# A change to a kernel

A Trainium2 kernel in Tile for eight cores. Each change is traced through the code before it is run; then its result is given, and at the end why.

## The inputs

From the reference program:

~~~python
D_MODEL = 1024
BATCH = 1
SEQ = 256
DEPTH = 2
GRID_W = 64
CTX_LEN = 256
N_MIXERS = 3
N_MOD = 6
EPS = 1e-6
S5_GROUP = 16
S5_GROUPS = D_MODEL // S5_GROUP
S5_STATE = 64
N_DIRS = 2
DT_MIN = 1e-3
DT_MAX = 1e-1
POOL_WINDOWS = (2, 4, 8, 16)
POOL_GROUPS = len(POOL_WINDOWS)
POOL_WIDTH = D_MODEL // POOL_GROUPS
FNET_GROUPS = 4
FNET_WIDTH = D_MODEL // FNET_GROUPS
D_FF = 2816
N_EXPERTS = 8
TOP_K = 2
D_FF_EXPERT = 3584
N_S5_LAYERS = (DEPTH - 1) // N_MIXERS + 1
N_POOL_LAYERS = (DEPTH - 2) // N_MIXERS + 1
N_FNET_LAYERS = (DEPTH - 3) // N_MIXERS + 1
N_DENSE_LAYERS = (DEPTH + 1) // 2
N_MOE_LAYERS = DEPTH // 2
kernel_name = "hybrid_s5_pool_fourier_moe_dit"
~~~

The reference program's inputs, by name, type and shape, before any split over the cores:

~~~text
x: bfloat16 [1, 256, 1024]
c: bfloat16 [1, 1024]
ctx: bfloat16 [1, 256, 1024]
c_ctx: bfloat16 [1024]
ada_w: bfloat16 [2, 1024, 6144]
ada_b: bfloat16 [2, 6144]
norm_mix: bfloat16 [2, 1024]
norm_ffn: bfloat16 [2, 1024]
norm_final: bfloat16 [1024]
s5_lambda_re: bfloat16 [1, 2, 64, 64]
s5_lambda_im: bfloat16 [1, 2, 64, 64]
s5_log_step: bfloat16 [1, 2, 64]
s5_b_re: bfloat16 [1, 2, 64, 64, 16]
s5_b_im: bfloat16 [1, 2, 64, 64, 16]
s5_c_re: bfloat16 [1, 2, 64, 16, 64]
s5_c_im: bfloat16 [1, 2, 64, 16, 64]
s5_d: bfloat16 [1, 1024]
s5_glu_w: bfloat16 [1, 1024, 1024]
s5_glu_b: bfloat16 [1, 1024]
pool_w: bfloat16 [1, 4, 256, 256]
pool_b: bfloat16 [1, 1024]
pool_scale: bfloat16 [1, 1024]
fnet_w: bfloat16 [0, 1024, 1024]
fnet_b: bfloat16 [0, 1024]
ffn_w_gate: bfloat16 [1, 1024, 2816]
ffn_w_up: bfloat16 [1, 1024, 2816]
ffn_w_down: bfloat16 [1, 2816, 1024]
moe_router: bfloat16 [1, 1024, 8]
moe_w_gate: bfloat16 [1, 8, 1024, 3584]
moe_w_up: bfloat16 [1, 8, 1024, 3584]
moe_w_down: bfloat16 [1, 8, 3584, 1024]
~~~

## The kernel

This version passes the check below. Parts that the changes do not touch are left out, as marked.

~~~python
import contextlib
import numpy as np
import ml_dtypes
import concourse.bass as bass
from concourse import mybir
DBG = None
BF = mybir.dt.bfloat16
F32 = mybir.dt.float32
ALU = mybir.AluOpType
ACTF = mybir.ActivationFunctionType
S3 = ("core_a", "core_b", "hbm")
EPS = 1e-6
def input_shard_spec():
    g = (None, None, S3)
    return {
        "s5_lambda_re": g + (None,),
        "s5_lambda_im": g + (None,),
        "s5_log_step": g,
        "s5_b_re": g + (None, None),
        "s5_b_im": g + (None, None),
        "s5_c_re": g + (None, None),
        "s5_c_im": g + (None, None),
        "s5_d": (None, S3),
        "s5_glu_w": (None, None, S3),
        "s5_glu_b": (None, S3),
        "ffn_w_gate": (None, None, S3),
        "ffn_w_up": (None, None, S3),
        "ffn_w_down": (None, S3, None),
        "moe_w_gate": (None, ("core_a", "core_b"), None, "hbm"),
        "moe_w_up": (None, ("core_a", "core_b"), None, "hbm"),
        "moe_w_down": (None, ("core_a", "core_b"), "hbm", None),
    }
def _consts():
    kk = np.tile(np.concatenate([7.0 - np.arange(8), [1.0, 8.0, 0.5], 8.0 * np.arange(64)]), (128, 1))
    kk[64:, 0:8] = np.arange(8)
    f32 = np.ascontiguousarray(kk.astype(np.float32))
    iota = np.tile(np.arange(256), (128, 1))
# ... lines 38 to 65 left out
def kernel(tc, ins, outs):
    nc = tc.nc
    V, A, PL, T, SP = nc.vector, nc.scalar, nc.gpsimd, nc.tensor, nc.sync
    out = outs[0]
    dep = mybir.DependencyInfo(mybir.DependencyClass.Sync, mybir.DependencyReason.DATA)
    def after(i, m):
        tc.add_manual_dep(i.ins, m.ins.name, dep, reason="pace")
        return i
    def dump(name, ap):
        if DBG is None:
            return
        t = nc.dram_tensor("dbg_" + name, list(ap.shape), ap.dtype, kind="Internal")
        DBG[name] = "dbg_" + name
        SP.dma_start(out=t[:] if len(ap.shape) == 1 else t[:], in_=ap)
    pid_sp = SP.partition_id()
    pid_v = V.partition_id()
    pid_p = PL.partition_id()
    cb_np, cs_np = _consts()
    cb_d = nc.inline_tensor(cb_np, name="cst_bf16")
    m4_d = nc.inline_tensor(np.ascontiguousarray(np.tile(np.eye(32), (4, 4)).astype(np.float32)), name="cst_m4")
    cs_d = nc.inline_tensor(cs_np, name="cst_shift")
    with (
        tc.sbuf_pool(name="P", bufs=1) as P,
        tc.sbuf_pool(name="RB", bufs=1) as RBP,
        tc.sbuf_pool(name="C", bufs=1) as C,
        tc.sbuf_pool(name="R", bufs=1) as R,
        tc.psum_pool(name="PSA", bufs=4) as PSA,
        tc.psum_pool(name="PSB", bufs=2) as PSB,
    ):
        def psa(shape=(128, 512), dt=F32):
            return PSA.tile(list(shape), dt, name="pa", tag="pa")
        def psb(shape=(128, 1024), dt=F32):
            return PSB.tile(list(shape), dt, name="pb", tag="pb")
        cur = {"A": 57344, "B": 114688, "G": 43008, "W": 28672}
        def ralloc(reg, shape, dt, name):
            n = int(np.prod(shape[1:])) * (4 if dt == F32 else 2)
            t = R.tile(list(shape), dt, name=name, tag=name, offset=cur[reg])
            cur[reg] += (n + 31) // 32 * 32
            lim = {"A": 114688, "B": 172032, "G": 57344, "W": 43008}[reg]
            assert cur[reg] <= lim, (name, cur[reg])
            return t
        def ct(shape, dt, name, off):
            return C.tile(list(shape), dt, name=name, tag=name, offset=off)
        def pt(shape, dt, name):
            return P.tile(list(shape), dt, name=name, tag=name)
        RB0 = RBP.tile([128, 2048], BF, name="RB0")
        RB1 = RBP.tile([128, 2048], BF, name="RB1")
        adag = RBP.tile([128, 8, 18], F32, name="adag")
        cball = pt([128, 1432], BF, "cb")
        kk = cball[:, 0:150].bitcast(F32)
        cb = cball[:, 152:1432]
        iota = cb[:, 1024:1280]
        ident = cb[:, 0:128]
        sel = cb[:, 128:256].rearrange("p (s c) -> p s c", s=2)
        poolm = cb[:, 256:768].rearrange("p (w c) -> p w c", w=4)
        tri = cb[:, 768:896]
        ones = cb[:, 896:1024]
        es = contextlib.ExitStack()
        cc = es.enter_context(tc.collective(replica_groups=[list(range(8))], shared_outs=[RB0[:], RB1[:], adag[:]], sems=13))
        def ag(dst, src, i, pat, rearr=False):
            kw = {"rearrange": pat} if rearr else {"repeat": pat}
            inc = cc.remote_dma_broadcast_einops(dst, src, remote_sem=cc.sems[i], **kw)
            return cc.wait_inc(cc.sems[i], inc, acquire=[dst])
        ccol = pt([128, 2, 8], BF, "ccol")
        lam = ralloc("G", [8, 2, 128], BF, "lam")
        lst = pt([8, 2], BF, "lst")
        dcolb = pt([128, 1], BF, "dcolb")
        Bsb = ralloc("G", [128, 2, 8, 16], BF, "Bsb")
        Csb = ralloc("G", [128, 2, 128], BF, "Csb")
        epsc = pt([128, 1], F32, "epsc")
        V.memset(epsc[:], EPS)
        mhalf = pt([128, 1], F32, "mhalf")
        V.memset(mhalf[:], -0.5)
        dum2 = pt([128, 1], F32, "dum2")
        zz = pt([128, 128], BF, "zz")
        V.memset(zz[:], 0.0)
        SP.dma_start(out=lst[:], in_=ins["s5_log_step"][0].rearrange("d g -> g d"))
        SP.dma_start(out=lam[:, 0, :].rearrange("g (d p) -> g d p", d=2), in_=ins["s5_lambda_re"][0].rearrange("d g p -> g d p"))
        SP.dma_start(out=lam[:, 1, :].rearrange("g (d p) -> g d p", d=2), in_=ins["s5_lambda_im"][0].rearrange("d g p -> g d p"))
        A.dma_start(out=cball[:, 0:280], in_=cb_d[:, 0:280])
        A.activation(dum2[:], mhalf[:], ACTF.Exp)
        SP.dma_start(out=ccol[:, 0, :], in_=ins["c_ctx"][:].rearrange("(p k) -> p k", k=8))
        SP.dma_start(out=ccol[:, 1, :], in_=ins["c"][0].rearrange("(p k) -> p k", k=8))
        X = ralloc("B", [128, 4, 1024], BF, "X")
        for d in range(2):
            for i, n in enumerate(("s5_b_re", "s5_b_im")):
                SP.dma_start(out=Bsb[64 * d : 64 * d + 64, i], in_=ins[n][0, d].rearrange("g p h -> p g h"))
        SP.dma_start(out=X[64:128], in_=ins["x"][0].rearrange("(p s) n -> p s n", s=4))
        for i, n in enumerate(("s5_c_re", "s5_c_im")):
            SP.dma_start(out=Csb[:, i, :].rearrange("q (d p) -> q d p", d=2), in_=ins[n][0].rearrange("d g h p -> (g h) d p"))
        wm = ralloc("A", [128, 8, 2, 128], BF, "wm")
        awv = [ins["ada_w"][l].rearrange("(p k) n -> p k n", k=8) for l in range(2)]
        SP.dma_start(out=wm[:, :, 0, :], in_=awv[0][:, :, bass.ds(pid_sp * 128, 128)])
        rowt = pt([1, 3, 128], BF, "rowt")
        SP.dma_start(out=rowt[:, 0, :], in_=ins["ada_b"][0:1, bass.ds(pid_sp * 128, 128)])
        SP.dma_start(out=rowt[:, 1, :], in_=ins["ada_b"][0:1, bass.ds(pid_sp * 128 + 1024, 128)])
        SP.dma_start(out=rowt[:, 2, :], in_=ins["norm_mix"][0:1, bass.ds(pid_sp * 128, 128)])
        SP.dma_start(out=wm[:, :, 1, :], in_=awv[0][:, :, bass.ds(pid_sp * 128 + 1024, 128)])
        SP.dma_start(out=cb[:, 128:1024], in_=cb_d[:, 280:1176])
        csh = ralloc("B", [128, 480], BF, "csh")
        SP.dma_start(out=dcolb[:], in_=ins["s5_d"][0].rearrange("(p o) -> p o", o=1))
        AN = (4, 5)
        awb = [ralloc("A", [128, 8, 128 * AN[l]], BF, "awb%d" % l) for l in range(2)]
        cur["A"] += 6144
        vr = ralloc("G", [50, 128], BF, "vr")
        def lawb(l, h):
            SP.dma_start(out=awb[l][:, 4 * h : 4 * h + 4], in_=awv[l][:, 4 * h : 4 * h + 4, bass.ds(pid_sp * (128 * AN[l]) + (6144 - 1024 * AN[l]), 128 * AN[l])])
        def lvb(l):
            SP.dma_start(out=vr[41 + 4 * l : 45 + 5 * l], in_=ins["ada_b"][l, bass.ds(pid_sp * (128 * AN[l]) + (6144 - 1024 * AN[l]), 128 * AN[l])].rearrange("(t p) -> t p", p=128))
        lawb(0, 0)
        lvb(0)
        lvb(1)
        SP.dma_start(out=vr[0:8], in_=ins["norm_mix"][1].rearrange("(k p) -> k p", p=128))
        lawb(0, 1)
        SP.dma_start(out=vr[8:24], in_=ins["norm_ffn"][:].rearrange("l (k p) -> (l k) p", p=128))
        SP.dma_start(out=vr[24:32], in_=ins["pool_b"][0].rearrange("(k p) -> k p", p=128))
        SP.dma_start(out=vr[32:40], in_=ins["pool_scale"][0].rearrange("(k p) -> k p", p=128))
        SP.dma_start(out=vr[40:41], in_=ins["s5_glu_b"][:])
# ... lines 184 to 186 left out
        SP.dma_start(out=gluw[:], in_=ins["s5_glu_w"][0].rearrange("(k p) n -> p k n", p=128))
# ... lines 188 to 190 left out
        SP.dma_start(out=wfg[:], in_=ins["ffn_w_gate"][0].rearrange("(k p) n -> p k n", p=128))
        SP.dma_start(out=wfu[:], in_=ins["ffn_w_up"][0].rearrange("(k p) n -> p k n", p=128))
        poolw = pt([128, 8, 256], BF, "poolw")
        SP.dma_start(out=wfd[:, 0:2], in_=ins["ffn_w_down"][0, 0:256].rearrange("(k p) n -> p k n", p=128))
        SP.dma_start(out=wfd[0:96, 2], in_=ins["ffn_w_down"][0, 256:352])
# ... lines 196 to 200 left out
        def load_gu(i, up, qs, m=None):
            wl, src, base, nm = (wu, usrc, 57344, "wu%d") if up else (wg, gsrc, 0, "wg%d")
            if wl[i] is None:
                wl[i] = R.tile([128, 8, 896], BF, name=nm % i, tag=nm % i, offset=base + 14336 * i)
            t = wl[i]
            for a_, b_ in qs:
                d_ = SP.dma_start(out=t[:, a_:b_], in_=src[i // 2][:, a_:b_, 896 * (i % 2) : 896 * (i % 2) + 896])
                if m is not None:
                    after(d_, m)
        FULL = ((0, 4), (4, 8))
        def load_d(p):
            t = R.tile([128, 28, 256], BF, name="wd%d" % p, tag="wd%d" % p, offset=114688 + 14336 * p)
            for a_, b_ in ((0, 14), (14, 28)) if p < 3 else ((0, 14), (14, 21), (21, 28)):
                SP.dma_start(out=t[:, a_:b_], in_=dsrc[a_ // 14][:, a_ % 14 : a_ % 14 + b_ - a_, 256 * p : 256 * p + 256])
            wd[p] = t
        def rsq(dst, src, n, shape, E_=PL):
            E_.tensor_scalar(dst, src, 1.0 / n, EPS, ALU.mult, ALU.add)
            PL.tensor_tensor(dst, dst, mhalf[:].to_broadcast(shape), ALU.pow)
        def warm(n, al=psa):
            wt_ = al()
            for _ in range(n):
                T.matmul(wt_[:, 0:512], ident, cb[:, 0:512], start=True, stop=True)
        ms = contextlib.ExitStack()
        ms.enter_context(tc.manual_schedule(engines={mybir.EngineType.PE, mybir.EngineType.Activation, mybir.EngineType.DVE, mybir.EngineType.SP, mybir.EngineType.Pool}))
        zi_ = ralloc("G", [128, 384], BF, "zi_")
        osel = pt([128, 2, 32], BF, "osel")
        PL.memset(zi_[:], 0.0)
        PL.dma_start(out=X[0:64], in_=ins["ctx"][0].rearrange("(p s) n -> p s n", s=4))
        PL.tensor_copy(zi_[:, 128:256], ident)
        PL.tensor_copy(osel[:, 0], zi_[:, bass.ds(pid_p * 32 + 128, 32)])
        PL.tensor_copy(osel[:, 1], zi_[:, bass.ds(pid_p * 32, 32)])
        lstb = ralloc("G", [8, 128], BF, "lstb")
        V.tensor_copy(lstb[:].rearrange("g (d p) -> g d p", d=2), lst[:].unsqueeze(2).to_broadcast([8, 2, 64]))
        pl_ = psa((128, 24), BF)
        for i, s in enumerate((lam[:, 0, :], lam[:, 1, :], lstb[:])):
            T.transpose(pl_[:, 8 * i : 8 * i + 8], s, ident[0:8, 0:8])
        lt = pt([128, 24], F32, "lt")
        V.tensor_copy(lt[:], pl_[:])
        lre, lim = lt[:, 0:8], lt[:, 8:16]
        sm = ralloc("G", [128, 16, 8], F32, "sm")
        _n = [0]
        def small():
            _n[0] += 1
            return sm[:, _n[0] - 1, :]
        step = small()
        A.activation(step, lt[:, 16:24], ACTF.Exp)
        a_, yb = small(), small()
        V.tensor_tensor(a_, lre, step, ALU.mult)
        V.scalar_tensor_tensor(yb, lim, 1.0 / (2 * np.pi), step, ALU.mult, ALU.mult)
        E = ralloc("G", [128, 8, 10], F32, "E")
        V.tensor_tensor(E[:], a_.unsqueeze(2).to_broadcast([128, 8, 10]), kk[:, 0:10].unsqueeze(1).to_broadcast([128, 8, 10]), ALU.mult)
        A.activation(E[:], E[:], ACTF.Exp)
        th = small()
        A.activation(th, a_, ACTF.Tanh, scale=0.5)
        sct = pt([128, 2, 8], F32, "sct")
        A.activation(sct[:], ccol[:], ACTF.Tanh, scale=0.5)
        MG = 12582912.0
        TPI = 6.283185
        ph = ralloc("A", [128, 2, 8, 64], F32, "ph")
        pr = ralloc("A", [128, 2, 8, 64], F32, "pr")
        phs = ralloc("G", [128, 2, 8, 11], F32, "phs")
        prs = ralloc("G", [128, 2, 8, 11], F32, "prs")
        def phase(E_, ph_, pr_, k0, k1):
            n = k1 - k0
            E_.tensor_tensor(ph_[:, 0], yb.unsqueeze(2).to_broadcast([128, 8, n]), kk[:, k0:k1].unsqueeze(1).to_broadcast([128, 8, n]), ALU.mult)
            E_.tensor_scalar(ph_[:, 1], ph_[:, 0], 0.25, None, ALU.add)
            E_.tensor_scalar(pr_[:], ph_[:], MG, -MG, ALU.add, ALU.add)
            E_.tensor_tensor(ph_[:], ph_[:], pr_[:], ALU.subtract)
        phase(V, phs, prs, 0, 11)
        V.memset(csh[:], 0.0)
        V.tensor_copy(csh[:, 112:240], ident)
        with nc.allow_low_precision("sums of at most one nonzero term"):
            V.tensor_reduce(csh[:, 464:480], ident.rearrange("p (a b) -> p b a", b=16), mybir.AxisListType.X, ALU.add)
        sc2 = pt([128, 2, 8], F32, "sc2")
        V.scalar_tensor_tensor(sc2[:], sct[:], 1.0, ccol[:], ALU.add, ALU.mult)
        sch = pt([128, 2, 8], BF, "sch")
        V.tensor_scalar(sch[:], sc2[:], 0.5, None, ALU.mult)
        scb = sch[:, 1]
        em1, t0 = small(), small()
        V.tensor_scalar(t0, th, -1.0, 1.0, ALU.mult, ALU.add)
        V.reciprocal(t0, t0)
        V.scalar_tensor_tensor(em1, th, 2.0, t0, ALU.mult, ALU.mult)
        nr, t1, t2, t3, t4, l2, kr, ki = [small() for _ in range(8)]
        V.tensor_tensor(l2, lre, lre, ALU.mult)
        V.tensor_tensor(t3, lim, lim, ALU.mult)
        V.tensor_tensor(l2, l2, t3, ALU.add)
        V.reciprocal(l2, l2)
        tr = ralloc("G", [128, 2, 8, 11], F32, "tr")
        A.activation(tr[:].rearrange("p a g k -> p (a g k)"), phs[:].rearrange("p a g k -> p (a g k)"), ACTF.Sin, scale=TPI)
        PW = ralloc("G", [128, 2, 8, 9], F32, "PW")
        V.tensor_tensor(PW[:, 0], E[:, :, 0:9], tr[:, 1, :, 0:9], ALU.mult)
        V.tensor_tensor(PW[:, 1], E[:, :, 0:9], tr[:, 0, :, 0:9], ALU.mult)
        Px = ralloc("A", [128, 2, 8, 8, 16], BF, "Px")
        for i in range(2):
            A.activation(Px[:, i], PW[:, i, :, 0:8].unsqueeze(3).to_broadcast([128, 8, 8, 16]), ACTF.Copy)
        Ct = ralloc("G", [128, 3, 8, 16], BF, "Ct")
        pc = psa((128, 256), BF)
# ... lines 298 to 305 left out
        V.tensor_tensor(t1, nr, lre, ALU.mult)
        V.tensor_tensor(t4, nr, lim, ALU.mult)
        V.tensor_tensor(t1, t1, t2, ALU.add)
        V.tensor_tensor(t3, t3, t4, ALU.subtract)
        V.tensor_tensor(kr, t1, l2, ALU.mult)
        V.tensor_tensor(ki, t3, l2, ALU.mult)
        Bb = ralloc("G", [128, 2, 8, 16], BF, "Bb")
        bt = ralloc("G", [128, 4, 8, 16], F32, "bt")
        krb, kib = kr.unsqueeze(2).to_broadcast([128, 8, 16]), ki.unsqueeze(2).to_broadcast([128, 8, 16])
        V.tensor_tensor(bt[:, 0], Bsb[:, 0], krb, ALU.mult)
        V.tensor_tensor(bt[:, 1], Bsb[:, 1], kib, ALU.mult)
        V.tensor_tensor(bt[:, 2], Bsb[:, 1], krb, ALU.mult)
        V.tensor_tensor(bt[:, 3], Bsb[:, 0], kib, ALU.mult)
        V.tensor_tensor(Bb[:, 0], bt[:, 0], bt[:, 1], ALU.subtract)
        V.tensor_tensor(Bb[:, 1], bt[:, 2], bt[:, 3], ALU.add)
        m1 = ralloc("A", [128, 8, 8, 16], BF, "m1")
        m2 = ralloc("A", [128, 8, 8, 16], BF, "m2")
        Bp = ralloc("A", [128, 2, 8, 8, 16], BF, "Bp")
        def bx(t):
            return t.unsqueeze(2).to_broadcast([128, 8, 8, 16])
        rot = ct([128, 2, 8, 64], BF, "rot", 0)
        phase(PL, ph, pr, 11, 75)
        sqs = ralloc("B", [128, 2, 1024], BF, "sqs")
        ss0 = pt([128, 4], F32, "ss0")
        for s in range(4):
            A.activation(sqs[:, s % 2, :], X[:, s, :], ACTF.Square, accum_out=ss0[:, s : s + 1])
        A.activation(Ct[:, 0:2].rearrange("p a g h -> p (a g h)"), pc[:], ACTF.Copy)
        A.activation(Ct[:, 2].rearrange("p g h -> p (g h)"), pc[:, 128:256], ACTF.Copy, scale=-1.0)
        inv0 = pt([128, 4], F32, "inv0")
        rsq(inv0[:, 0:3], ss0[:, 0:3], 1024, [128, 3])
        rsq(inv0[:, 3:4], ss0[:, 3:4], 1024, [128, 1])
        for i in range(2):
            V.tensor_tensor(m1[:], Px[:, 0], bx(Bb[:, i]), ALU.mult)
            V.tensor_tensor(m2[:], Px[:, 1], bx(Bb[:, 1 - i]), ALU.mult)
            V.tensor_tensor(Bp[:, i], m1[:], m2[:], ALU.subtract if i == 0 else ALU.add)
        xo = ralloc("B", [128, 4, 128], BF, "xo")
        V.tensor_copy(xo[:], X[:, :, bass.ds(pid_v * 128, 128)])
        rs_, rc_ = rot[:, 0], rot[:, 1]
        Asc = ct([128, 8, 64], F32, "Asc", 2048)
        PL.tensor_copy(Asc[:], E[:, :, 9:10].to_broadcast([128, 8, 64]))
        PL.memset(Asc[:, :, 0:1], 0.0)
        identf = pt([128, 128], F32, "identf")
        PL.tensor_copy(identf[:], ident)
        dgd = ralloc("A", [128, 128], BF, "dgd")
        V.tensor_scalar(dgd[:], ident, dcolb[:], None, ALU.mult)
        C1 = ralloc("A", [128, 2, 8, 16], BF, "C1")
        l1r, l1i = PW[:, 0, :, 8:9].to_broadcast([128, 8, 16]), PW[:, 1, :, 8:9].to_broadcast([128, 8, 16])
        pm = psa((128, 384))
        for j in range(2):
            for k in range(8):
                for c in range(2):
                    o = pm[64 * c : 64 * c + 64, 128 * j : 128 * j + 128]
                    T.matmul(o, sch[:, c, k : k + 1].to_broadcast([128, 64]), wm[:, k, j, :], start=(k == 0), stop=False)
            for c in range(2):
                T.matmul(pm[64 * c : 64 * c + 64, 128 * j : 128 * j + 128], ones[0:1, 0:64], rowt[:, j, :], start=False, stop=True)
        T.matmul(pm[:, 256:384], ones[0:1, :], rowt[:, 2, :], start=True, stop=True)
        modc = ralloc("G", [128, 3, 128], F32, "modc")
        A.activation(modc[:, 0], pm[:, 256:384], ACTF.Copy)
        A.activation(modc[:, 2], pm[:, 0:128], ACTF.Copy)
        V.scalar_tensor_tensor(modc[:, 1], pm[:, 128:256], 1.0, modc[:, 0], ALU.add, ALU.mult)
        u = ralloc("G", [128, 8, 4, 16], BF, "u")
        for s in range(4):
            V.scalar_tensor_tensor(u[:, :, s, :], xo[:, s, :].rearrange("p (g h) -> p g h", g=8), inv0[:, s : s + 1], modc[:, 1].rearrange("p (g h) -> p g h", g=8), ALU.mult, ALU.mult)
        V.tensor_tensor(u[:], u[:], modc[:, 2].rearrange("p (g h) -> p g h", g=8).unsqueeze(2).to_broadcast([128, 8, 4, 16]), ALU.add)
        PL.tensor_tensor(bt[:, 0], Ct[:, 0], l1r, ALU.mult)
        PL.tensor_tensor(bt[:, 1], Ct[:, 1], l1i, ALU.mult)
        PL.tensor_tensor(bt[:, 2], Ct[:, 0], l1i, ALU.mult)
        PL.tensor_tensor(bt[:, 3], Ct[:, 2], l1r, ALU.mult)
        PL.tensor_tensor(C1[:, 0], bt[:, 0], bt[:, 1], ALU.subtract)
        PL.tensor_tensor(C1[:, 1], bt[:, 3], bt[:, 2], ALU.subtract)
        CY = ralloc("B", [128, 2, 8, 8, 16], BF, "CY")
        rev = slice(None, None, -1)
        pn1 = ralloc("A", [128, 8, 8, 16], BF, "pn1")
        pn2 = ralloc("A", [128, 8, 8, 16], BF, "pn2")
        def cy(E_, n1, n2, i):
            E_.tensor_tensor(n1[:], Px[:, 0, :, rev], bx(C1[:, i]), ALU.mult)
            E_.tensor_tensor(n2[:], Px[:, 1, :, rev], bx(C1[:, 1 - i]), ALU.mult)
            E_.tensor_tensor(CY[:, i], n1[:], n2[:], ALU.add if i == 0 else ALU.subtract)
        cy(PL, pn1, pn2, 1)
        cy(V, m1, m2, 0)
        BpT = ralloc("B", [128, 8, 2, 128], BF, "BpT")
        for q in range(2):
            pb = psb((128, 4, 2, 128), BF)
            for g in range(4):
                for i in range(2):
                    T.transpose(pb[:, g, i, :], Bp[:, i, 4 * q + g].rearrange("p k h -> p (k h)"), ident)
            A.activation(BpT[:, 4 * q : 4 * q + 4].rearrange("p g i c -> p (g i c)"), pb[:].rearrange("p g i c -> p (g i c)"), ACTF.Copy)
        xT = ct([128, 64, 4], F32, "xT", 7680)
        px = psa((128, 4, 64), BF)
        for s in range(4):
            T.transpose(px[:, s, :], xo[64:128, s, :], ident[64:128, 64:128])
        U = ct([128, 8, 64], BF, "U", 4096)
        pu = psa((128, 8, 64))
        for g in range(8):
            for sh in range(2):
                T.matmul(pu[64 * sh : 64 * sh + 64, g, :], u[:, g].rearrange("p s h -> p (s h)"), sel[:, sh, :], start=True, stop=True)
        A.activation(U[:], pu[:], ACTF.Copy)
        A.activation(rot[:].rearrange("p a g k -> p (a g k)"), ph[:].rearrange("p a g k -> p (a g k)"), ACTF.Sin, scale=TPI)
        vc = pt([128, 50], F32, "vc")
        adao = pt([128, 9], F32, "adao")
        def ada_t(pa_, l, t):
            for k in range(8):
                T.matmul(pa_[:, t : t + 1], awb[l][:, k, 128 * t : 128 * t + 128], scb[:, k : k + 1], start=(k == 0), stop=False)
            c_ = 41 + 4 * l + t
            T.matmul(pa_[:, t : t + 1], vr[:], ident[0:50, c_ : c_ + 1], start=False, stop=True)
        def ada_out(pa_, l):
            a_, b_ = (0, 4) if l == 0 else (4, 9)
            i_ = A.activation(adao[:, a_:b_], pa_[:, 0 : b_ - a_], ACTF.Copy)
            ag(adag[:, :, a_:b_], adao[:, a_:b_], 8 * l, "R p f -> S p R f")
            return i_
        K2 = ralloc("W", [128, 2, 128], BF, "K2")
        def k2(d):
            pk = psa((128, 128))
            sl = slice(64 * d, 64 * d + 64)
            for g in range(8):
                o = pk[:, 16 * g : 16 * g + 16]
                T.matmul(o, Bp[sl, 0, g].rearrange("p k h -> p (k h)"), Ct[sl, 0, g], start=(g == 0), stop=False)
                T.matmul(o, Bp[sl, 1, g].rearrange("p k h -> p (k h)"), Ct[sl, 2, g], start=False, stop=(d == 1 and g == 7))
            if d == 0:
                T.matmul(pk[:], csh[:, 352:480], dgd[:], start=False, stop=True)
            return pk
        end_a = cur["A"]
        cur["A"] = 57344 + 28672
        Ssb = ralloc("A", [128, 2, 512], BF, "Ssb")
        w = ralloc("A", [128, 2, 512], BF, "w")
        tm = ralloc("A", [128, 4, 512], BF, "tm")
        cur["A"] = end_a
        G = ralloc("A", [128, 2, 8, 64], BF, "G")
        H = [ralloc("W", [128, 8, 32], BF, "H%d" % i) for i in range(2)]
# ... lines 435 to 437 left out
        for i in range(2):
            pS = psa((128, 8, 64))
            for g in range(8):
                T.matmul(pS[0:64, g, :], BpT[:, g, i, 0:64], U[:, g, :], start=True, stop=True)
                ur = U[:, g, :].rearrange("p (b c) -> p b c", b=2)[:, :, ::-1]
                T.matmul(pS[64:128, g, :], BpT[:, g, i, 64:128], ur, start=True, stop=True)
            A.activation(Ssb[:, i], pS[:].rearrange("p g c -> p (g c)"), ACTF.Copy)
        ada_t(pad0, 0, 0)
        ada_t(pad0, 0, 1)
        A.activation(K2[:, 1], pk0[:], ACTF.Copy)
        A.activation(xT[:], px[:].rearrange("p s c -> p c s"), ACTF.Copy)
        pk1 = k2(0)
        A.activation(K2[:, 0], pk1[:], ACTF.Copy)
        pT = psb((128, 8, 128))
        for t in range(8):
# ... lines 453 to 457 left out
        for h in range(2):
            A.activation(Tg[:, :, 4 * h : 4 * h + 4, :], pT[:, 4 * h : 4 * h + 4].rearrange("p t (g h) -> p g t h", g=8), ACTF.Copy)
        ada_t(pad0, 0, 2)
        ada_t(pad0, 0, 3)
# ... lines 462 to 485 left out
        FT = [(0, 128), (128, 128), (256, 96)]
        pYs = [psa((32, 4, 128)) for _ in range(2)]
        pbias = psa((128, 6))
        def bias_mm(i, wt):
            for f, (o, n) in enumerate(FT):
                for k in range(8):
                    T.matmul(pbias[0:n, 3 * i + f : 3 * i + f + 1], wt[:, k, o : o + n], shb[:, 0, k : k + 1], start=(k == 0), stop=(k == 7))
        def pyo(g):
            return pYs[g // 4][:, g % 4, :]
# ... lines 495 to 499 left out
        V.tensor_copy(ysb[0][:].rearrange("c t g h -> c g t h"), pYs[0][:].rearrange("c g (t h) -> c g t h", t=8))
        A.activation(ysb[1][:].rearrange("c t g h -> c g t h"), pYs[1][:].rearrange("c g (t h) -> c g t h", t=8), ACTF.Copy)
        V.tensor_copy(ada[:, 0, 16:48].rearrange("p (r t) -> p r t", r=8), adag[:, :, 0:4])
        shb = pt([128, 2, 8], BF, "shb")
        V.tensor_copy(shb[:, 0], ada[:, 0, 24:32])
# ... lines 505 to 511 left out
        zi = A.activation(z[:], pz[:].rearrange("p t c -> p c t"), ACTF.Gelu_apprx_tanh)
        zall = RB0[:].rearrange("p (r t) -> p r t", r=8)
        ag(zall, z[:].rearrange("p c t -> p (c t)"), 1, "R p f -> S p R f")
        after(SP.dma_start(out=poolw[:], in_=ins["pool_w"][0].rearrange("g (k p) n -> p (g k) n", p=128)), zi)
        r8 = ralloc("W", [8, 128, 8], BF, "r8")
        after(SP.dma_start(out=r8[:], in_=ins["moe_router"][0].rearrange("(k p) e -> k p e", p=128)), zi)
        after(SP.dma_start(out=cb[:, 1024:1280], in_=cb_d[:, 1176:1432]), zi)
# ... lines 519 to 521 left out
        own = pt([128, 4], F32, "own")
        V.tensor_copy(own[:], ada[:, 0, bass.ds(pid_v + 16, 25)][:, ::8])
        gm0h = pt([128, 1], F32, "gm0h")
        V.tensor_scalar(gm0h[:], own[:, 0:1], 0.5, None, ALU.mult)
# ... lines 526 to 528 left out
        V.memset(bcol[:], 0.0)
        def fold(E_, wt, k):
            if E_ is A:
                A.activation(wt[:, k], wt[:, k], ACTF.Copy, scale=wcols[:, 0, k : k + 1])
            else:
                V.tensor_scalar(wt[:, k], wt[:, k], wcols[:, 0, k : k + 1], None, ALU.mult)
# ... lines 535 to 550 left out
        gt = ct([128, 256], BF, "gt", 16896)
        A.activation(gt[:], pg[:], ACTF.Tanh, bias=glubh[:], scale=0.5)
        gq = ct([128, 256], F32, "gq", 15872)
        V.scalar_tensor_tensor(gq[:], gt[:], 1.0, z[:].rearrange("p c t -> p (c t)"), ALU.add, ALU.mult)
        h1b = ct([128, 256], BF, "h1b", 9728)
        hi_ = V.scalar_tensor_tensor(h1b[:], gq[:], gm0h[:], xT[:].rearrange("p c s -> p (c s)"), ALU.mult, ALU.add)
        hall = RB1[:].rearrange("p (r t) -> p r t", r=8)
        ag(hall, h1b[:], 2, "R p f -> S p R f")
        load_gu(0, False, ((5, 6),), hi_)
        for t in range(3, 5):
# ... lines 561 to 581 left out
        INV = ct([128, 256], F32, "INV", 14848)
        act = ct([128, 3, 256], BF, "act", 4096)
        V.tensor_tensor(sq[:, 0:5], hall[:, 0:5], hall[:, 0:5], ALU.mult)
        A.activation(sq[:, 5:8], hall[:, 5:8], ACTF.Square)
        p2s = []
        def gu(f, i, p2):
            o, n = FT[f]
            for k in range(8):
                T.matmul(p2[0:n, i, :], (wfg, wfu)[i][:, k, o : o + n], hall[:, k, :], start=(k == 0), stop=(k == 7))
# ... lines 591 to 597 left out
        ivf = pt([128, 2], F32, "ivf")
        A.activation(rs2[:], pss[:], ACTF.Sqrt, bias=epsc[:], scale=1.0 / 1024)
        A.activation(dum2[:], gt[:, 0:1], ACTF.Silu)
        V.reciprocal(ivf[:], rs2[:])
        V.tensor_copy(ada[:, 1, 8:48].rearrange("p (r t) -> p r t", r=8), adag[:, :, 4:9])
        gp = pt([128, 2, 8], F32, "gp")
        V.tensor_tensor(gp[:, 0], ada[:, 1, 16:24], vc[:, 32:40], ALU.mult)
# ... lines 605 to 607 left out
        for v in range(1, 2):
            PL.tensor_tensor(dgp[:, v], ident.unsqueeze(1).to_broadcast([128, 8, 128]), gp[:, v].unsqueeze(2).to_broadcast([128, 8, 128]), ALU.mult)
        for v in range(1):
            PL.tensor_tensor(dgp[:, v], ident.unsqueeze(1).to_broadcast([128, 8, 128]), gp[:, v].unsqueeze(2).to_broadcast([128, 8, 128]), ALU.mult)
        gu(0, 1, p0)
        pin = psa((128, 256))
        for tt in range(2):
            T.matmul(pin[:, 128 * tt : 128 * tt + 128], ivf[:, tt : tt + 1].to_broadcast([128, 128]), identf[:], start=True, stop=True)
        V.tensor_copy(INV[:], pin[:])
        p1 = psa((128, 2, 256))
# ... lines 618 to 624 left out
        gus = [C.tile([128, 2, 256], BF, name="gu_%d" % f, tag="gu_%d" % f, offset=(5632, 6656, 18944)[f]) for f in range(3)]
        def e1(f, p_):
            n = FT[f][1]
            V.tensor_tensor(gus[f][0:n], p_[0:n], INV[0:n].unsqueeze(1).to_broadcast([n, 2, 256]), ALU.mult)
            A.activation(gus[f][0:n, 0], gus[f][0:n, 0], ACTF.Silu, bias=bcol[0:n, f : f + 1])
        def e2(f):
            n = FT[f][1]
            V.scalar_tensor_tensor(act[0:n, f], gus[f][0:n, 1], bcol[0:n, 3 + f : 4 + f], gus[f][0:n, 0], ALU.add, ALU.mult)
# ... lines 633 to 643 left out
        def down(m, f):
            o, n = FT[f]
            d_ = pda[m][:] if m < 4 else pdb[m // 2 - 2][:, m % 2, 0:256]
            T.matmul(d_, wfd[0:n, f, m * 128 : m * 128 + 128], act[0:n, f], start=(f == 0), stop=(f == 2))
# ... lines 648 to 652 left out
        for m in range(4):
            if m % 2 == 0:
                A.activation(ffo[:, m], pda[m][:], ACTF.Copy)
            else:
                V.tensor_copy(ffo[:, m], pda[m][:])
        V.tensor_copy(ffo[:, 4:6], pdb[0][:, :, 0:256])
        fi_ = A.activation(ffo[:, 6:8], pdb[1][:, :, 0:256], ACTF.Copy)
        par = RB0[:].rearrange("p (r t) -> p r t", r=8)
        ag(par, ffo[:], 3, "R p S f -> S p R f", rearr=True)
        load_gu(2, False, ((7, 8),), fi_)
        load_gu(0, True, ((0, 3),), fi_)
        V.scalar_tensor_tensor(wcols[:, 1], ada[:, 1, 8:16], 1.0, vc[:, 0:8], ALU.add, ALU.mult)
        V.scalar_tensor_tensor(wcols[:, 2], ada[:, 1, 32:40], 1.0, vc[:, 16:24], ALU.add, ALU.mult)
        V.tensor_copy(shb[:, 1], ada[:, 1, 24:32])
        V.tensor_tensor(R9[:], r9f[:], wcols[:, 2].unsqueeze(2).to_broadcast([128, 8, 8]), ALU.mult)
        V.tensor_copy(R9o[:], R9[:, bass.ds(pid_v, 1), :])
        ph2 = psa((128, 2, 128))
        warm(2)
# ... lines 671 to 675 left out
        def pfold(k):
            g = k // 2
            V.scalar_tensor_tensor(poolw[:, k], poolw[:, k], wcols[:, 1, k : k + 1], pr2[:, 256 * g : 256 * g + 256], ALU.mult, ALU.mult)
# ... lines 679 to 688 left out
        def pw_t(q):
            pb = psb((128, 8, 128), BF)
            for j in range(8):
                m = 8 * q + j
                g, oc, ic = m // 4, (m // 2) % 2, m % 2
                T.transpose(pb[:, j], poolw[:, 2 * g + ic, 128 * oc : 128 * oc + 128], ident)
            A.activation(pwT[:, 8 * q : 8 * q + 8], pb[:], ACTF.Copy)
        h2o = ct([128, 2, 128], BF, "h2o", 5632)
        h2i = V.tensor_copy(h2o[:], ph2[:])
        h2 = RB1[:].rearrange("p (t c) -> p t c", t=2)
        ag(RB1[:].rearrange("p (t r c) -> p t r c", t=2, r=8), h2o[:], 4, "R p t f -> S p t R f")
        xb = pt([128, 18], F32, "xb")
        jk = ct([128, 2, 128], BF, "jk", 6656)
        for tt in range(2):
            A.activation(jk[:, tt], ph2[:, tt], ACTF.Square, accum_out=xb[:, tt : tt + 1])
        pw_t(0)
        ph2T = psa((128, 256), BF)
# ... lines 706 to 712 left out
        xbi = V.tensor_copy(xb[:, 2:18], plp[:])
        ag(adag[:], xb[:], 7, "R p f -> S p R f")
        load_gu(0, True, ((3, 8),), xbi)
        for i in range(1, 3):
# ... lines 717 to 746 left out
        ssl = pt([128, 18], F32, "ssl")
        V.tensor_reduce(ssl[:], adag[:].rearrange("p r f -> p f r"), mybir.AxisListType.X, ALU.add)
        iv2 = pt([128, 2], F32, "iv2")
        A.activation(iv2[:], ssl[:, 0:2], ACTF.Sqrt, bias=epsc[:], scale=1.0 / 1024)
        V.reciprocal(iv2[:], iv2[:])
        pmw = ct([128, 2, 4, 128], BF, "pmw", 0)
# ... lines 753 to 761 left out
        for q in range(4):
            pp = pps[q % 2][:, q // 2]
            if q % 2 == 0:
                A.activation(plt_[:, 2 * q : 2 * q + 2], pp, ACTF.Copy)
            else:
                V.tensor_copy(plt_[:, 2 * q : 2 * q + 2], pp)
# ... lines 768 to 796 left out
        def sqa(tt, hh):
            cs = (c0, c1)[hh]
            A.activation((scr3, scr5)[tt][:, cs], h3[:, tt, cs], ACTF.Square, accum_out=ss3[:, tt, hh : hh + 1])
        def sqv(tt, hh):
            cs = (c0, c1)[hh]
            V.scalar_tensor_tensor((scr3, scr5)[tt][:, cs], h3[:, tt, cs], 1.0, h3[:, tt, cs], ALU.mult, ALU.mult, accum_out=ss3[:, tt, hh : hh + 1])
        V.tensor_copy(h3[:, 0, c0], pmx[0][0][:])
        A.activation(h3[:, 0, c1], pmx[0][1][:], ACTF.Copy)
        V.tensor_copy(h3[:, 1, c0], pmx[1][0][:])
        sqa(0, 0)
        sqv(0, 1)
        A.activation(h3[:, 1, c1], pmx[1][1][:], ACTF.Copy)
        sqa(1, 0)
        sqv(1, 1)
# ... lines 811 to 815 left out
        V.tensor_tensor(iv3[:], ss3[:, :, 0], ss3[:, :, 1], ALU.add)
        A.activation(iv3[:], iv3[:], ACTF.Sqrt, bias=epsc[:], scale=1.0 / 1024)
        V.tensor_copy(rb[:], prb2)
        V.tensor_tensor(lgc[:], ssl[:, 2:18].rearrange("p (t e) -> p t e", t=2), rb[:, 8:16].unsqueeze(1).to_broadcast([128, 2, 8]), ALU.add)
        V.tensor_tensor(lgc[:], pl9, lgc[:], ALU.add)
        A.activation(h3o[:], pres, ACTF.Copy)
        A.activation(dum2[:], gm0h[:], ACTF.Silu)
        V.reciprocal(iv3[:], iv3[:])
# ... lines 824 to 829 left out
        for tt in range(2):
            V.max(mx[:, tt], lg[:, tt, 0:8])
        le = lg[:, :, bass.ds((pid_v // 2) * 2, 2)]
        V.tensor_tensor(selb[:], le, mx[:, :, 1:2].to_broadcast([128, 2, 2]), ALU.is_ge)
        V.tensor_tensor(rt[:, 3], selb[:], iv3[:].unsqueeze(2).to_broadcast([128, 2, 2]), ALU.mult)
        ppos = px_[:, 32:38].rearrange("p (n e) -> p n e", e=2)
        pgq = [psb((128, 4, 256))]
        def zfill(n):
            for h in range(n):
                T.matmul(pgq[0][:, 2 * (h % 2) : 2 * (h % 2) + 2].rearrange("p j t -> p (j t)"), zz[:], cb[:, 0:512], start=True, stop=True)
# ... lines 840 to 847 left out
        Pw = ct([128, 2, 2, 256], BF, "Pw", 17920)
        ni_ = pt([128, 2], mybir.dt.int32, "ni_")
        V.tensor_scalar(ni_[:, 0:2], ppos[:, 2], 1.0, None, ALU.max)
        V.tensor_copy(rt[:, 4], ppos[:, 0:2])
        for e in range(2):
            for tt in range(2):
                V.tensor_scalar(Pi[:, e, tt], iota, rt[:, 4, tt, e : e + 1], rt[:, 3, tt, e : e + 1], ALU.is_equal, ALU.mult)
        _, (nreg, nregb) = nc.values_load_multi_w_load_instructions(ni_[0:1, 0:2], engines=[mybir.EngineType.PE], min_val=1, max_val=256)
        sr1 = [T.shape_register(0), T.shape_register(3)]
        T.move_shape([sr1[0]], [[(1, nreg)]])
        sr2 = T.shape_register(1)
        sr3 = T.shape_register(2)
        def dmm2(o, l, r_, **kw):
            return T.matmul(o.shape_from_register(sr2), l, r_.shape_from_register(sr2), **kw)
        def dmm(e, o, l, r_, **kw):
            i_ = T.matmul(o.shape_from_register(sr1[e]), l, r_.shape_from_register(sr1[e]), **kw)
            return i_
        xs = [ct([128, 8, 256], BF, "xs", 0), RB1[:].rearrange("p (k t) -> p k t", k=8)]
        pgq.append(psb((128, 4, 256)))
        def gather(e):
# ... lines 868 to 876 left out
            for j in range(4):
                V.tensor_scalar(xs[e][:, j], pgq[0][:, j], wcols[:, 2, j : j + 1], ada[:, 1, 24 + j : 25 + j], ALU.mult, ALU.add)
                k = 4 + j
                A.activation(xs[e][:, k], pgq[1][:, j], ACTF.Identity, scale=wcols[:, 2, k : k + 1], bias=ada[:, 1, 24 + k : 25 + k])
        gather(0)
        T.move_shape([sr1[1]], [[(1, nregb)]])
        T.move_shape([sr2], [[(1, (((nreg + 127) // 128 + (nregb + 127) // 128) // 3) * 255 + 1)]])
        T.move_shape([sr3], [[(1, 512 - ((nreg + nregb + 382) // 512) * 511)]])
        V.tensor_tensor(rt[:, 0, 0], mx[:, :, 0], mx[:, :, 1], ALU.add)
        V.scalar_tensor_tensor(rt[:, 1], rt[:, 0, 0].unsqueeze(2).to_broadcast([128, 2, 2]), -0.5, le, ALU.mult, ALU.add)
        A.activation(rt[:, 2], rt[:, 1], ACTF.Tanh)
        V.tensor_scalar(rt[:, 2], rt[:, 2], 0.5, 0.5, ALU.mult, ALU.add)
# ... lines 889 to 929 left out
        nf4 = R.tile([128, 256], BF, name="nf4", tag="nf4", offset=57344)
        for q in range(4):
            SP.dma_start(out=nf4[32 * q : 32 * q + 32], in_=ins["norm_final"][256 * q : 256 * q + 256].partition_broadcast(32))
        m4 = R.tile([128, 128], F32, name="m4", tag="m4", offset=57856)
        SP.dma_start(out=m4[:], in_=m4_d[:])
        mo = R.tile([128, 8, 2, 3, 32], BF, name="mo", tag="mo", offset=0)
        mob = R.tile([128, 8, 2, 32], BF, name="mob", tag="mob", offset=3072)
        yT = R.tile([128, 8, 2, 256], BF, name="yT", tag="yT", offset=4096)
        yb_ = R.tile([128, 8, 4, 128], BF, name="yb", tag="yb", offset=14336)
        def dtile(m, e):
            if m < 6:
                return pgs[m % 4][:, e]
            return pgs[2][:, m - 6] if e == 0 else pgs[(3, 0)[m - 6]][:, 0]
        def fin_a(m, e0=0, e1=2):
# ... lines 944 to 947 left out
            else:
                A.activation(d_, src, ACTF.Copy, scale=sc)
            tp = psb((128, 2 * (e1 - e0), 128), BF)
            for e in range(e0, e1):
                for sl_ in range(2):
                    T.transpose(tp[:, 2 * (e - e0) + sl_], yT[:, m, e, 128 * sl_ : 128 * sl_ + 128], ident)
            if m in (0, 2, 4, 6):
                A.activation(yb_[:, m, 2 * e0 : 2 * e1], tp[:], ACTF.Copy)
            else:
                V.tensor_copy(yb_[:, m, 2 * e0 : 2 * e1], tp[:])
        def fin_s(m, po, e):
            for i in (2 * e, 2 * e + 1):
                (dmm2 if i % 2 else T.matmul)(po, yb_[:, m, i], pwt[:, i], start=(i == 0), stop=(i == 3))
        def fin_b(m, po=None):
            if po is None:
                po = psb((128, 256))[:]
                fin_s(m, po, 0)
            fin_s(m, po, 1)
            ov = mo[:, :, m % 2, m // 2, :] if m < 6 else mob[:, :, m % 2, :]
            iv_ = po.rearrange("p (s f) -> p s f", s=8)
            if m in (0, 2, 4, 7):
                V.tensor_copy(ov, iv_)
            else:
                A.activation(ov, iv_, ACTF.Copy)
        def busy(n):
            wt_ = psb()
            for _ in range(n):
                T.matmul(wt_[:, 0:512], ident, cb[:, 0:512], start=True, stop=True)
        def pace():
            wt_ = psb()
            T.matmul(wt_[:, 0:512].shape_from_register(sr3), ident, cb[:, 0:512].shape_from_register(sr3), start=True, stop=True)
        def dn(m, f):
            q, j = m // 2, m % 2
            e = f // 14
            dmm(e, dtile(m, e), wd[q][:, f, 128 * j : 128 * j + 128], am[f // 4][:, f % 4], start=(f % 14 == 0), stop=(f % 14 == 13))
# ... lines 983 to 997 left out
        fin_b(5)
        mpa = RB0[:, 0:1536].rearrange("p (r h x) -> p r h x", r=8, h=2)
        mpb = RB0[:, 1536:2048].rearrange("p (r h x) -> p r h x", r=8, h=2)
        ag(RB0[:, 0:1536].rearrange("p (r f) -> p r f", r=8), mo[:].rearrange("p s h q f -> p s (h q f)"), 5, "R p S f -> S p R f", rearr=True)
        pace()
        po67 = [pgs[1][:, 0], pgs[2][:, 0]]
# ... lines 1004 to 1017 left out
        fin_b(7, po67[1])
        rb5 = RB0[:, 1536:2048].rearrange("p (r f) -> p r f", r=8)
        inc5 = cc.remote_dma_broadcast_einops(rb5, mob[:].rearrange("p s h f -> p s (h f)"), remote_sem=cc.sems[9], rearrange="R p S f -> S p R f")
        ph4 = psa((128, 256))
        for h in range(2):
# ... lines 1023 to 1026 left out
        busy(2)
        cc.wait_inc(cc.sems[9], inc5, acquire=[rb5])
        for h in range(2):
            o = ph4[96:128, 128 * h : 128 * h + 128]
# ... lines 1031 to 1033 left out
        scr4 = R.tile([128, 256], BF, name="scr4", tag="scr4", offset=58368)
        h4o = R.tile([128, 256], BF, name="h4o", tag="h4o", offset=58880)
        ss4 = pt([128, 2], F32, "ss4")
        A.activation(scr4[:], ph4[:], ACTF.Square, accum_out=ss4[:, 0:1])
        psf = psa((128, 1))
        T.matmul(psf[:], m4[:], ss4[:, 0:1], start=True, stop=True)
        iv4 = pt([128, 1], F32, "iv4")
        tn = R.tile([128, 256], F32, name="tn", tag="tn", offset=59392)
        V.tensor_tensor(tn[:], ph4[:], nf4[:], ALU.mult)
        A.activation(iv4[:], psf[:], ACTF.Sqrt, bias=epsc[:], scale=1.0 / 1024)
        V.reciprocal(iv4[:], iv4[:])
        V.tensor_scalar(h4o[:], tn[:], iv4[:], None, ALU.mult)
        fins = [RB1[32 * i : 32 * i + 32].rearrange("p (r c) -> p r c", r=8) for i in range(4)]
        s6 = (6, 10, 11, 12)
        inc6 = [cc.remote_dma_broadcast_einops(fins[i], h4o[32 * i : 32 * i + 32], remote_sem=cc.sems[s6[i]], repeat="R p f -> S p R f") for i in range(4)]
        for i in range(4):
            cc.wait_inc(cc.sems[s6[i]], inc6[i], acquire=[fins[i]])
            (SP if i % 2 == 0 else A).dma_start(out=out[0, :, 256 * i : 256 * i + 256].rearrange("(r t) c -> t r c", t=32), in_=fins[i])
        ms.close()
        es.close()
~~~

## The check

Each version is built for the chip and then run in the instruction-level simulator with its race detector on. The run must end, and the outputs must be finite and agree with the reference within bounds. A version can fail by a data race, a semaphore race, a deadlock, NaN or inf, wrong values, a read of memory that it has not written, or a refusal by the build. The simulator fills memory that was never written with NaN and refuses most reads of bytes that still belong to an earlier tile. Tile gives a tile its slot at its first write; tiles of one tag take their slots in the order in which the code first writes them, while other ready work may be reordered; a deadlock over slots is found when the kernel is built.

## Change 1, to the kernel above

~~~diff
--- before.py
+++ after.py
@@ -13,6 +13,8 @@
 def input_shard_spec():
     g = (None, None, S3)
     return {
+        "x": g,
+        "ctx": g,
         "s5_lambda_re": g + (None,),
         "s5_lambda_im": g + (None,),
         "s5_log_step": g,
@@ -111,6 +113,7 @@
         RB0 = RBP.tile([128, 2048], BF, name="RB0")
         RB1 = RBP.tile([128, 2048], BF, name="RB1")
         adag = RBP.tile([128, 8, 18], F32, name="adag")
+        ssx = RBP.tile([128, 8, 4], F32, name="ssx")
         cball = pt([128, 1432], BF, "cb")
         kk = cball[:, 0:150].bitcast(F32)
         cb = cball[:, 152:1432]
@@ -121,12 +124,14 @@
         tri = cb[:, 768:896]
         ones = cb[:, 896:1024]
         es = contextlib.ExitStack()
-        cc = es.enter_context(tc.collective(replica_groups=[list(range(8))], shared_outs=[RB0[:], RB1[:], adag[:]], sems=13))
+        cc = es.enter_context(tc.collective(replica_groups=[list(range(8))], shared_outs=[RB0[:], RB1[:], adag[:], ssx[:]], sems=14))
         def ag(dst, src, i, pat, rearr=False):
             kw = {"rearrange": pat} if rearr else {"repeat": pat}
             inc = cc.remote_dma_broadcast_einops(dst, src, remote_sem=cc.sems[i], **kw)
             return cc.wait_inc(cc.sems[i], inc, acquire=[dst])
         ccol = pt([128, 2, 8], BF, "ccol")
+        xo = ralloc("B", [128, 4, 128], BF, "xo")
+        cur["B"] += 7168
         lam = ralloc("G", [8, 2, 128], BF, "lam")
         lst = pt([8, 2], BF, "lst")
         dcolb = pt([128, 1], BF, "dcolb")
@@ -143,14 +148,13 @@
         SP.dma_start(out=lam[:, 0, :].rearrange("g (d p) -> g d p", d=2), in_=ins["s5_lambda_re"][0].rearrange("d g p -> g d p"))
         SP.dma_start(out=lam[:, 1, :].rearrange("g (d p) -> g d p", d=2), in_=ins["s5_lambda_im"][0].rearrange("d g p -> g d p"))
         A.dma_start(out=cball[:, 0:280], in_=cb_d[:, 0:280])
+        A.dma_start(out=xo[64:128], in_=ins["x"][0].rearrange("(p s) n -> p s n", s=4))
         A.activation(dum2[:], mhalf[:], ACTF.Exp)
         SP.dma_start(out=ccol[:, 0, :], in_=ins["c_ctx"][:].rearrange("(p k) -> p k", k=8))
         SP.dma_start(out=ccol[:, 1, :], in_=ins["c"][0].rearrange("(p k) -> p k", k=8))
-        X = ralloc("B", [128, 4, 1024], BF, "X")
         for d in range(2):
             for i, n in enumerate(("s5_b_re", "s5_b_im")):
                 SP.dma_start(out=Bsb[64 * d : 64 * d + 64, i], in_=ins[n][0, d].rearrange("g p h -> p g h"))
-        SP.dma_start(out=X[64:128], in_=ins["x"][0].rearrange("(p s) n -> p s n", s=4))
         for i, n in enumerate(("s5_c_re", "s5_c_im")):
             SP.dma_start(out=Csb[:, i, :].rearrange("q (d p) -> q d p", d=2), in_=ins[n][0].rearrange("d g h p -> (g h) d p"))
         wm = ralloc("A", [128, 8, 2, 128], BF, "wm")
@@ -225,7 +229,7 @@
         zi_ = ralloc("G", [128, 384], BF, "zi_")
         osel = pt([128, 2, 32], BF, "osel")
         PL.memset(zi_[:], 0.0)
-        PL.dma_start(out=X[0:64], in_=ins["ctx"][0].rearrange("(p s) n -> p s n", s=4))
+        PL.dma_start(out=xo[0:64], in_=ins["ctx"][0].rearrange("(p s) n -> p s n", s=4))
         PL.tensor_copy(zi_[:, 128:256], ident)
         PL.tensor_copy(osel[:, 0], zi_[:, bass.ds(pid_p * 32 + 128, 32)])
         PL.tensor_copy(osel[:, 1], zi_[:, bass.ds(pid_p * 32, 32)])
@@ -252,6 +256,11 @@
         A.activation(E[:], E[:], ACTF.Exp)
         th = small()
         A.activation(th, a_, ACTF.Tanh, scale=0.5)
+        sqs = ralloc("B", [128, 4, 128], BF, "sqs")
+        cur["B"] += 4096
+        ss0 = pt([128, 4], F32, "ss0")
+        for s in range(4):
+            A.activation(sqs[:, s], xo[:, s, :], ACTF.Square, accum_out=ss0[:, s : s + 1])
         sct = pt([128, 2, 8], F32, "sct")
         A.activation(sct[:], ccol[:], ACTF.Tanh, scale=0.5)
         MG = 12582912.0
@@ -260,11 +269,15 @@
         pr = ralloc("A", [128, 2, 8, 64], F32, "pr")
         phs = ralloc("G", [128, 2, 8, 11], F32, "phs")
         prs = ralloc("G", [128, 2, 8, 11], F32, "prs")
-        def phase(E_, ph_, pr_, k0, k1):
+        def phase(E_, ph_, pr_, k0, k1, mid=None, late=None):
             n = k1 - k0
             E_.tensor_tensor(ph_[:, 0], yb.unsqueeze(2).to_broadcast([128, 8, n]), kk[:, k0:k1].unsqueeze(1).to_broadcast([128, 8, n]), ALU.mult)
+            if mid:
+                mid()
             E_.tensor_scalar(ph_[:, 1], ph_[:, 0], 0.25, None, ALU.add)
             E_.tensor_scalar(pr_[:], ph_[:], MG, -MG, ALU.add, ALU.add)
+            if late:
+                late()
             E_.tensor_tensor(ph_[:], ph_[:], pr_[:], ALU.subtract)
         phase(V, phs, prs, 0, 11)
         V.memset(csh[:], 0.0)
@@ -324,22 +337,18 @@
         def bx(t):
             return t.unsqueeze(2).to_broadcast([128, 8, 8, 16])
         rot = ct([128, 2, 8, 64], BF, "rot", 0)
-        phase(PL, ph, pr, 11, 75)
-        sqs = ralloc("B", [128, 2, 1024], BF, "sqs")
-        ss0 = pt([128, 4], F32, "ss0")
-        for s in range(4):
-            A.activation(sqs[:, s % 2, :], X[:, s, :], ACTF.Square, accum_out=ss0[:, s : s + 1])
+        inv0 = pt([128, 4], F32, "inv0")
+        sst = pt([128, 4], F32, "sst")
+        def rsx():
+            V.tensor_reduce(sst[:], ssx[:].rearrange("p r s -> p s r"), mybir.AxisListType.X, ALU.add)
+            rsq(inv0[:], sst[:], 1024, [128, 4])
+        phase(PL, ph, pr, 11, 75, lambda: ag(ssx[:], ss0[:], 13, "R p f -> S p R f"), rsx)
         A.activation(Ct[:, 0:2].rearrange("p a g h -> p (a g h)"), pc[:], ACTF.Copy)
         A.activation(Ct[:, 2].rearrange("p g h -> p (g h)"), pc[:, 128:256], ACTF.Copy, scale=-1.0)
-        inv0 = pt([128, 4], F32, "inv0")
-        rsq(inv0[:, 0:3], ss0[:, 0:3], 1024, [128, 3])
-        rsq(inv0[:, 3:4], ss0[:, 3:4], 1024, [128, 1])
         for i in range(2):
             V.tensor_tensor(m1[:], Px[:, 0], bx(Bb[:, i]), ALU.mult)
             V.tensor_tensor(m2[:], Px[:, 1], bx(Bb[:, 1 - i]), ALU.mult)
             V.tensor_tensor(Bp[:, i], m1[:], m2[:], ALU.subtract if i == 0 else ALU.add)
-        xo = ralloc("B", [128, 4, 128], BF, "xo")
-        V.tensor_copy(xo[:], X[:, :, bass.ds(pid_v * 128, 128)])
         rs_, rc_ = rot[:, 0], rot[:, 1]
         Asc = ct([128, 8, 64], F32, "Asc", 2048)
         PL.tensor_copy(Asc[:], E[:, :, 9:10].to_broadcast([128, 8, 64]))
@@ -364,8 +373,10 @@
         A.activation(modc[:, 2], pm[:, 0:128], ACTF.Copy)
         V.scalar_tensor_tensor(modc[:, 1], pm[:, 128:256], 1.0, modc[:, 0], ALU.add, ALU.mult)
         u = ralloc("G", [128, 8, 4, 16], BF, "u")
+        xn = ralloc("B", [128, 4, 128], F32, "xn")
         for s in range(4):
-            V.scalar_tensor_tensor(u[:, :, s, :], xo[:, s, :].rearrange("p (g h) -> p g h", g=8), inv0[:, s : s + 1], modc[:, 1].rearrange("p (g h) -> p g h", g=8), ALU.mult, ALU.mult)
+            A.activation(xn[:, s], xo[:, s, :], ACTF.Copy, scale=inv0[:, s : s + 1])
+        V.tensor_tensor(u[:], xn[:].rearrange("p s (g h) -> p g s h", g=8), modc[:, 1].rearrange("p (g h) -> p g h", g=8).unsqueeze(2).to_broadcast([128, 8, 4, 16]), ALU.mult)
         V.tensor_tensor(u[:], u[:], modc[:, 2].rearrange("p (g h) -> p g h", g=8).unsqueeze(2).to_broadcast([128, 8, 4, 16]), ALU.add)
         PL.tensor_tensor(bt[:, 0], Ct[:, 0], l1r, ALU.mult)
         PL.tensor_tensor(bt[:, 1], Ct[:, 1], l1i, ALU.mult)
~~~

### Trace

1. The diff, hunk by hunk.
   - Spec: `"x": g` and `"ctx": g` split the last axis over the cores.
   - New shared tile `ssx` [128,8,4] F32; it joins `shared_outs`; `sems` goes 13 to 14.
   - `xo` moves to the start of region B, with `cur["B"] += 7168`; `X` goes; both loads now fill `xo`, from the A and PL queues.
   - `sqs` becomes [128,4,128], plus a 4096 gap; four Squares move earlier on A, over `xo`.
   - `phase` gets `mid` and `late`: a broadcast on semaphore 13, then `rsx` (V reduce into `sst`, `rsq` into `inv0`).
   - The old `inv0` block and the V copy into `xo` go.
   - `xn` [128,4,128] F32 appears in B; A scales into it; one V multiply replaces four.

2. Shapes of the loads. `x` is 1 × 256 × 1024 globally (BATCH, SEQ, D_MODEL); an eighth of the last axis is 128, so `ins["x"][0]` is [256,128]. `"(p s) n -> p s n", s=4` gives [64,4,128], which fits `xo[64:128]`. CTX_LEN 256 gives the same for `xo[0:64]`. Does the shard match the old `bass.ds(pid_v * 128, 128)`? `s5_d` uses the same S3 split, and its 128 channels form `dgd`, which acts on the same channels beside `wm` columns at `pid_sp * 128`. The two numberings already have to agree, so each core holds the same 128 columns as before. Closed.

3. Who writes `xo` before its first read? A's DMA fills partitions 64 to 127 and PL's fills 0 to 63; both are tracked writes to the tile and stand before the Squares, so Tile makes A wait for both. Every one of the 4 × 128 columns is covered. `X` has no remaining printed use; its printed readers were the old Squares and the copy. Lines 298-305, 435-437 and 462-485 are unseen, and nothing is concluded from them.

4. Region B in bytes. `xo` takes 114688 to 115712; the gap brings the cursor to 122880, where `X` ended. `csh` takes 960, to 123840. Hidden allocations in lines 184-190, if any are in B, come next and shift equally in neither version. `sqs` takes 1024 plus 4096, which equals the former 4096 plus the former `xo`'s 1024. The cursor agrees there. `xn` then adds 2048, pushing `CY` and `BpT` up by 2048. With only the printed tiles, `xn` is 128960 to 131008, `CY` ends at 135104, `BpT` at 139200, against 172032. The assert has ample room.

5. Do later tiles at fixed offsets still respect `xn`? With only the printed tiles, `load_d(0)` covers 114688 to 129024 and `load_d(1)` 129024 to 143360, overlapping `xn`. A `wd` tile on those bytes is a new R tile, so its first write waits for the release of `xn`, whose last reader is the V multiply into `u`. That multiply depends on nothing from `wd`. No cycle arises from the new neighbour.

6. Pool space outside R. `ssx` adds 128 bytes to RB and `sst` one 32-byte unit to P; `inv0` and `ss0` existed before. The P total cannot be formed because many tiles are in omitted lines; the growth is 160 bytes.

7. The sum. Each core's `ss0[:, s]` is the sum of squares over its own 128 columns. `"R p f -> S p R f"` with source [128,4] fills `ssx` [128,8,4], as `adao` [128,4] fills `adag[:, :, 0:4]`. For s=0 to s=3, `"p r s -> p s r"` with X-axis add collapses the eight `r` slots into `sst[:, s]`. `rsq` divides by 1024 and adds EPS, then the power -0.5. That is the full-row mean square as before, apart from summation order. Output of the reduce is F32, so no low-precision check applies.

8. Ordering of the exchange. Is `ssx` read before the peers write? `ag` ends with `cc.wait_inc(cc.sems[13], inc, acquire=[dst])` and V's reduce is traced after it on `ssx`. Index 13 is valid with 14 semaphores, and printed uses are 0, 1, 2, 3, 4, 5, 7, 8, 9, 6, 10, 11, 12. No other increment meets that wait. `ssx` has no earlier local access and is broadcast to once, so no remote write lands on a buffer still being read. Being in `shared_outs`, it takes the same readiness handshake as `adag`.

9. Could the wait deadlock? To send, a core needs its four Squares. On A they follow `th`, which needs `a_` from V, then `lt` from the early transposes. None waits on Pool's `phase`. `mid` is called after Pool's first multiply, which needs `yb` and `kk`, early too. V meets the reduce after `Bb`; everything before it on V (`PW`, `nr`, `bt`) needs A's Sin and T's early work, not `inv0`. Pool then waits for `sst`, makes `inv0`, and subtracts. No core needs another's later work to reach its send. Closed by those program positions.

10. `late` sits between `pr_` and the subtract. `ph_` and `pr_` are untouched by `rsx`, so `rot` gets the same phases. Pool instructions do not form a barrier between cores by the Trainium skill's GPSIMD page, but `rsq`'s two steps are tracked accesses to `inv0`, so Tile makes the second wait for the first.

11. `xn`: `A.activation(xn[:, s], xo[:, s, :], ACTF.Copy, scale=inv0[:, s : s + 1])`. The scale is a [128,1] pointer operand, which ScalarE takes per the Trainium skill's ScalarE page. A reaches it after `modc`, which waits for `pm`; `pm` needs `sch` from V, positioned before the reduce. V next computes `modc[:, 1]` and then waits for all four `xn` slices. A's work there needs only `inv0` and `pm`. No loop closes.

12. The V multiply: `"p s (g h) -> p g s h"` gives [128,8,4,16] with element steps 16, 128, 1; the `modc` side has step 0 on `s`. Output `u` is [128,8,4,16]. Both inputs start at partition 0, so the quadrant hang of the Trainium skill's VectorE page does not arise. Value: (x·inv)·mod in F32, rounded to BF once, as before.

13. Late users: `px` transposes `xo[64:128]`, unchanged data. `xo`'s slot at 114688 is followed by an unused gap, so nothing rewrites it before those transposes except `wd0`, which waits for release.

14. Weighing. The riskiest new access is V's read of `ssx`, written by eight cores; `cc.wait_inc(cc.sems[i], inc, acquire=[dst])` on its own semaphore closes it. The remaining doubt is the unprinted P total and any hidden use of `X`. The forecast is a pass.

Verdict before the run: it passes the check (chance of passing: 84 in 100).

### Result

The version passed the check.

## Why change 1 passed

A near version read memory that it had not written, or went out of bounds:

~~~text
concourse.bass_interp.WorkerFailure: Worker process crashed during simulation: 1 (exit code 1), 3 (exit code 1), 4 (exit code 1), 5 (exit code 1), 6 (exit code 1), 7 (exit code 1), 8 (exit code 1)
Worker 1 raised RuntimeError: Attempt to read data for sbuf tensor ssx_121 (id: 9) accessed memory that's uninitialized
(The other workers' errors are in this exception's `raised`, and on stderr.)
~~~

From that version to this one:

~~~diff
--- before.py
+++ after.py
@@ -340,6 +340,8 @@
         inv0 = pt([128, 4], F32, "inv0")
         sst = pt([128, 4], F32, "sst")
-        V.tensor_reduce(sst[:], ssx[:].rearrange("p r s -> p s r"), mybir.AxisListType.X, ALU.add)
-        phase(PL, ph, pr, 11, 75, lambda: ag(ssx[:], ss0[:], 13, "R p f -> S p R f"), lambda: rsq(inv0[:], sst[:], 1024, [128, 4]))
+        def rsx():
+            V.tensor_reduce(sst[:], ssx[:].rearrange("p r s -> p s r"), mybir.AxisListType.X, ALU.add)
+            rsq(inv0[:], sst[:], 1024, [128, 4])
+        phase(PL, ph, pr, 11, 75, lambda: ag(ssx[:], ss0[:], 13, "R p f -> S p R f"), rsx)
         A.activation(Ct[:, 0:2].rearrange("p a g h -> p (a g h)"), pc[:], ACTF.Copy)
         A.activation(Ct[:, 2].rearrange("p g h -> p (g h)"), pc[:, 128:256], ACTF.Copy, scale=-1.0)
~~~

The easiest place to break is the first read of `ssx`. No compute instruction writes that tile; the broadcasts of all eight cores, this core's own among them, fill it through `ag(ssx[:], ss0[:], 13, "R p f -> S p R f")`. By the settled rule for eight cores, `cc.wait_inc` as called here executes nothing: it makes this core's later accesses of the `acquire` buffers wait for the count. A read placed earlier in the program gets no wait.

The near version wrote `V.tensor_reduce(sst[:], ssx[:]...)` before the `phase(PL, ...)` call whose `mid` issues the broadcast and the `wait_inc`. Its run stopped with a read of `ssx_121` that was "uninitialized"; the message names the tensor, and the reduce is its only printed reader.

Here the reduce sits in `rsx`, passed as `late`. `phase` calls `mid()` after its first multiply and `late()` only after the `pr_` line, so the reduce is traced after `acquire=[dst]` and waits on semaphore 13, which no other printed call uses. All eight `r` slots are then filled: the pattern pushes each core's [128,4] sums to every core.

The sums are right because `xo` now holds only this core's 128 columns, and the reduce over `r` restores the 1024 of a row before `rsq` divides.

On a chip. No chip run of this version is shown, and a pass in the simulator leaves that open.

The trace in hindsight. The forecast was right. Step 8 decided it: it placed V's reduce after the `ag` call on `ssx` and tied it to `acquire=[dst]`, which is the very order the near version lacked.

Step 4 has a badly worded statement, "shift equally in neither version", which holds only if it means that they do not shift. The cursor after `csh` is the same before and after (`xo` 1024 + 7168 = 8192, the size of `X`), so hidden B tiles there do not move; its sums, 123840, 128960, 131008, 135104 and 139200, recount correctly for the printed tiles.

Step 8's handshake claim for `ssx` by likeness to `adag` rested on a guess about the builder. The pass settles, for the simulator, the doubts left in step 14 about space in P and a hidden use of `X`.

To carry over. When a local statistic becomes a broadcast one, check that the first read of the received tile is traced after the `wait_inc` that acquires it, following callbacks to the point where they are called.
